# A change to a kernel

A Trainium2 kernel in Tile for eight cores. Each change is traced through the code before it is run; then its result is given, and at the end why.

## The inputs

From the reference program:

~~~python
D_MODEL = 1024
BATCH = 1
SEQ = 2048
DEPTH = 1
HEAD_DIM = D_MODEL // 16
ATTN_HEADS = 6
ATTN_WIDTH = ATTN_HEADS * HEAD_DIM
ATTN_PATTERNS = ((128, 1), (512, 4), (2048, 16))
HEADS_PER_PATTERN = ATTN_HEADS // len(ATTN_PATTERNS)
CONV_GROUPS = 4
CONV_WIDTH = CONV_GROUPS * HEAD_DIM
CONV_TAPS = 31
LRU_HEADS = 6
LRU_WIDTH = LRU_HEADS * HEAD_DIM
LRU_CONV_TAPS = 4
LRU_C = 8.0
MIX_WIDTH = ATTN_WIDTH + CONV_WIDTH + LRU_WIDTH
D_FF = 4 * D_MODEL
RMS_EPS = 1e-6
LN_EPS = 1e-5
Q0 = 0
K0 = Q0 + ATTN_WIDTH
V0 = K0 + ATTN_WIDTH
CA0 = V0 + ATTN_WIDTH
CG0 = CA0 + CONV_WIDTH
LG0 = CG0 + CONV_WIDTH
LX0 = LG0 + LRU_WIDTH
IN_COLS = LX0 + LRU_WIDTH
kernel_name = "hymba_style_conv_dilattn_rglru_block"
_drawn_inputs = setup_float32
def setup_float32(seed: int = 0) -> dict:
    key = jax.random.key(0)
    ks = jax.random.split(key, 20)
    n = jax.random.normal
    f32 = jnp.float32
    x = n(ks[0], (BATCH, SEQ, D_MODEL), f32)
    norm1_g = 1.0 + 0.02 * n(ks[1], (DEPTH, D_MODEL), f32)
    w_in = n(ks[2], (DEPTH, D_MODEL, IN_COLS), f32) * D_MODEL ** -0.5
    conv_dw_w = n(ks[3], (DEPTH, CONV_TAPS, CONV_WIDTH), f32) * CONV_TAPS ** -0.5
    conv_dw_b = 0.02 * n(ks[4], (DEPTH, CONV_WIDTH), f32)
    conv_ln_g = 1.0 + 0.02 * n(ks[5], (DEPTH, CONV_WIDTH), f32)
    conv_ln_b = 0.02 * n(ks[6], (DEPTH, CONV_WIDTH), f32)
    lru_conv_w = n(ks[7], (DEPTH, LRU_CONV_TAPS, LRU_WIDTH), f32) * LRU_CONV_TAPS ** -0.5
    lru_conv_b = 0.02 * n(ks[8], (DEPTH, LRU_WIDTH), f32)
    blk = LRU_WIDTH // LRU_HEADS
    lru_wa = n(ks[9], (DEPTH, LRU_HEADS, blk, blk), f32) * blk ** -0.5
    lru_ba = 0.02 * n(ks[10], (DEPTH, LRU_WIDTH), f32)
    lru_wx = n(ks[11], (DEPTH, LRU_HEADS, blk, blk), f32) * blk ** -0.5
    lru_bx = 0.02 * n(ks[12], (DEPTH, LRU_WIDTH), f32)
    a_c = jax.random.uniform(ks[13], (DEPTH, LRU_WIDTH), f32, 0.9, 0.999)
    a0 = a_c ** (1.0 / LRU_C)
    lru_lambda = jnp.log(a0) - jnp.log1p(-a0)
    w_out = n(ks[14], (DEPTH, MIX_WIDTH, D_MODEL), f32) * MIX_WIDTH ** -0.5
    norm2_g = 1.0 + 0.02 * n(ks[15], (DEPTH, D_MODEL), f32)
    w_up = n(ks[16], (DEPTH, D_MODEL, D_FF), f32) * D_MODEL ** -0.5
    w_down = n(ks[17], (DEPTH, D_FF, D_MODEL), f32) * D_FF ** -0.5
    final_g = 1.0 + 0.02 * n(ks[18], (D_MODEL,), f32)
    return {"x": x, "norm1_g": norm1_g, "w_in": w_in, "conv_dw_w": conv_dw_w, "conv_dw_b": conv_dw_b,
            "conv_ln_g": conv_ln_g, "conv_ln_b": conv_ln_b, "lru_conv_w": lru_conv_w, "lru_conv_b": lru_conv_b,
            "lru_wa": lru_wa, "lru_ba": lru_ba, "lru_wx": lru_wx, "lru_bx": lru_bx, "lru_lambda": lru_lambda,
            "w_out": w_out, "norm2_g": norm2_g, "w_up": w_up, "w_down": w_down, "final_g": final_g}
def setup_float32(seed=0):
    import zlib
    import numpy as np
    out = dict(_drawn_inputs(seed))
    spreads = {}
    factors = {'norm1_g': 5.126,
     'conv_dw_b': 31.836,
     'conv_ln_g': 59.464,
     'conv_ln_b': 64.0,
     'lru_ba': 21.866,
     'lru_bx': 43.41,
     'norm2_g': 10.456,
     'final_g': 25.334,
     'lru_conv_b': 5.156}
    for name, (base, spread) in spreads.items():
        noise = np.random.default_rng([zlib.crc32(name.encode()), seed]).standard_normal(out[name].shape)
        drawn = base * np.exp(spread * noise) if base else spread * noise
        out[name] = __import__('jax').numpy.asarray(drawn.astype(out[name].dtype))
    for name, factor in factors.items():
        out[name] = (out[name] * factor).astype(out[name].dtype)
    return out
def setup_inputs():
    return {k: jnp.asarray(v).astype(jnp.bfloat16) for k, v in setup_float32(0).items()}
~~~

## The kernel

This version passes the check below. Parts that the changes do not touch are left out, as marked.

~~~python
import numpy as np
import ml_dtypes
import concourse.bass as bass
import concourse.tile as tile
from concourse import mybir
from concourse.dve_ops import TENSOR_TENSOR_REDUCE_ADD_MIN
from concourse.kernels.custom_comms.mesh import (
    tile_mesh_allgather_device,
    tile_mesh_alltoall_device,
)
BF = mybir.dt.bfloat16
F32 = mybir.dt.float32
ACT = mybir.ActivationFunctionType
ALU = mybir.AluOpType
AX = mybir.AxisListType
GROUPS = [list(range(8))]
BIG = 1.0e30
D = 1024
def input_shard_spec():
    return {}
def _tables():
    p = np.arange(128)
    ident = np.eye(128, dtype=np.float32)
    nat = (p % 16) * 8 + p // 16
    perm = np.zeros((128, 128), np.float32)
    perm[p, nat] = 1.0
    def neg(dist, ok):
        return np.where(ok, -dist, -BIG).astype(np.float32)
    kk = np.arange(256)
    d1 = nat[:, None] + 128 - kk[None, :]
    t1 = np.zeros((2, 128, 2, 256), np.float32)
    for later in range(2):
        for a in range(2):
            t1[later, :, a] = neg(d1, (d1 >= 0) & (d1 <= 128) & ((kk >= 128) | (later + a > 0)))
    base = lambda a: 256 * (p % 8) + 128 * a + 8 * (p // 8)
    own = 8 * np.arange(256)
    t3 = np.zeros((128, 2, 256), np.float32)
    t2 = np.zeros((2, 128, 2, 512), np.float32)
    for a in range(2):
        dt = base(a)[:, None] - own[None, :]
        t3[:, a] = neg(dt // 16, (dt >= 0) & (dt % 16 == 0))
        for half in range(2):
            shift = 4 if half == 0 else -4
            d = np.concatenate([dt, dt - shift], axis=1)
            t2[half, :, a] = neg(d // 4, (d >= 0) & (d <= 512))
    flags = np.zeros((8, 128, 10), np.float32)
    for c in range(8):
        flags[c, :, 0] = -BIG if c == 0 else 0.0
        flags[c, :, 1] = 0.0 if c == 0 else 1.0
        if c > 0:
            flags[c, :, 2 + c - 1] = 1.0
    slopes = 2.0 ** (-8.0 * np.arange(1, 7) / 6)
    s = [float(slopes[h] * (1, 4, 16)[h // 2]) for h in range(6)]
    qs = np.zeros((128, 3), np.float32)
    for h in range(6):
        qs[(h % 2) * 64 : (h % 2) * 64 + 64, h // 2] = 0.125 / s[h]
    return ident, perm, t1, t2, t3, flags, s, qs
def kernel(tc, ins, outs):
    nc = tc.nc
    out = outs[0]
    bf = lambda a: np.ascontiguousarray(a).astype(ml_dtypes.bfloat16)
    ident_n, perm_n, t1_n, t2_n, t3_n, flags_n, slope, qs_n = _tables()
    i_ident = nc.inline_tensor(bf(ident_n), "c_ident")
    packed = np.concatenate(
        [np.tile(np.eye(32, dtype=np.float32), (4, 1)), perm_n, t3_n.reshape(128, 512)], axis=1
    )
    i_pack = nc.inline_tensor(bf(packed), "c_pack")
    i_t1 = nc.inline_tensor(bf(t1_n), "c_tone")
    i_t2 = nc.inline_tensor(bf(t2_n), "c_ttwo")
    flags_n = np.concatenate([flags_n, np.broadcast_to(qs_n, (8, 128, 3))], axis=2)
    i_flags = nc.inline_tensor(np.ascontiguousarray(flags_n), "c_flags")
    x = ins["x"][0]
# ... lines 73 to 79 left out
    with es:
        P = lambda name, bufs=1, **k: es.enter_context(tc.tile_pool(name=name, bufs=bufs, **k))
        cp = P("const")
# ... lines 83 to 87 left out
        M = lambda name, bufs=1, **k: mes.enter_context(tc.tile_pool(name=name, bufs=bufs, **k))
        xp = M("xraw", 5)
        wk = M("work", 2)
        big = M("big")
        pp = P("psum", 1, space=bass.MemoryType.PSUM)
        BANKS = {"z": 2, "S": 3, "pt": 2, "O": 1}
        def bank(dtype=F32, tag="z"):
            return pp.tile([128, 512 if dtype == F32 else 1024], dtype, name=f"bank_{tag}", tag=tag, bufs=BANKS[tag])
        ident = cp.tile([128, 128], BF, name="ident")
        rows1 = cp.tile([11, 128], BF, name="rows1")
        nc.scalar.dma_start(rows1[0:8, :], ins["norm1_g"][0].rearrange("(a b) -> a b", b=128))
        nc.scalar.dma_start(rows1[8:11, :], ins["lru_lambda"][0].rearrange("(a b) -> a b", b=128))
        nc.scalar.dma_start(ident[:], i_ident[:])
        xs_view = x.rearrange("(a p r) d -> r a p d", a=2, r=8)
        xn_view = x.rearrange("(b p) d -> b p d", p=128)
        def load_x(kind, a, dst=None):
            t = dst if dst is not None else xp.tile([128, D], BF, name="xr")
            if kind == "own":
                nc.sync.dma_start(t[:], xs_view[bass.ds(pid, 1), a][0])
            elif kind == "oth":
                nc.sync.dma_start(t[:], xs_view[bass.ds((pid + 4) % 8, 1), a][0])
            else:
                nc.sync.dma_start(t[:], xn_view[bass.ds((pid * 2 + (15 + a)) % 16, 1)][0])
            return t
# ... lines 112 to 114 left out
        E = mybir.EngineType
        manual.enter_context(tc.manual_schedule(engines={E.PE, E.Activation, E.DVE, E.Pool}))
        ps = bank(BF)
        nc.tensor.transpose(ps[:, 0:11], rows1[:], ident[0:11, 0:11])
        g1c = cp.tile([128, 11], F32, name="g1c")
        nc.vector.tensor_copy(g1c[:], ps[:, 0:11])
        der = cp.tile([128, 32], F32, name="der")
        hba, hbx, sp, nsp, hlg, hlb = (slice(0, 3), slice(3, 6), slice(6, 9), slice(9, 12), slice(12, 14), slice(14, 16))
        dc = lambda s, i: der[:, s.start + i : s.start + i + 1]
        lam = g1c[:, 8:11]
        tmpc = cp.tile([128, 16], F32, name="tmpc")
# ... lines 126 to 129 left out
        nhalf = cp.tile([128, 2], F32, name="nhalf")
        nc.vector.memset(nhalf[:], -0.5)
        rows = cp.tile([128, 128], BF, name="rows")
        nc.gpsimd.memset(rows[:], 0.0)
        cols = cp.tile([128, 128], F32, name="cols")
        col = {}
        at = 0
        fold = lambda nm: ins[nm][0].rearrange("(a b) -> a b", b=128)
        params = [
            ("cw", 62, ins["conv_dw_w"][0].rearrange("k (t b) -> (k t) b", b=128)),
            ("rw", 12, ins["lru_conv_w"][0].rearrange("k (t b) -> (k t) b", b=128)),
            ("rb", 3, fold("lru_conv_b")),
            ("ba", 3, fold("lru_ba")),
            ("bx", 3, fold("lru_bx")),
# ... lines 144 to 148 left out
        def load_rows(some):
            nonlocal at
            for nm, n, src in some:
                nc.gpsimd.dma_start(rows[at : at + n, :], src)
                col[nm] = at
                at += n + (2 if nm == "cw" else 0)
        load_rows(params[:3])
        C = lambda nm, i=0: cols[:, col[nm] + i : col[nm] + i + 1]
        w_qk = wp.tile([128, 8, 768], BF, name="w_qk", tag="w")
        w_vc = wp.tile([128, 8, 896], BF, name="w_vc", tag="w")
        w_lr = wp.tile([128, 8, 768], BF, name="w_lr", tag="w")
        nc.sync.dma_start(w_qk[:, :, 0:384], w_in[:, :, 0:384])
        flags = cp.tile([128, 13], F32, name="flags")
# ... lines 162 to 164 left out
        pack = cp.tile([128, 672], BF, name="pack")
        nc.sync.dma_start(pack[:], i_pack[:])
        id32 = pack[:, 0:32]
        perm = pack[:, 32:160]
        tb3 = pack[:, 160:672].rearrange("p (a k) -> p a k", a=2)
        xr_oth = [load_x("oth", a) for a in range(2)]
        nc.sync.dma_start(w_vc[:, :, 0:384], w_in[:, :, 768:1152])
        tb2 = cp.tile([128, 2, 512], BF, name="tb2")
        nc.sync.dma_start(tb2[:], i_t2[bass.ds(pid // 4, 1)][0])
        x_keep = [keep.tile([128, D], BF, name=f"xk{a}") for a in range(2)]
# ... lines 175 to 177 left out
        wab = cp.tile([128, 2, 3, 128], BF, name="wab")
        nc.vector.memset(wab[:], 0.0)
        for g, nm in enumerate(("lru_wa", "lru_wx")):
# ... lines 181 to 185 left out
        tb1 = cp.tile([128, 2, 256], BF, name="tb1")
# ... lines 187 to 189 left out
        w_o = wp.tile([128, 8, D], BF, name="w_o", tag="w")
        nc.sync.dma_start(w_o[:], w_out)
        w_u = []
        for j in range(4):
            t = wp.tile([128, 8, 1024], BF, name=f"w_u{j}", tag="w")
            nc.sync.dma_start(t[:], w_up[:, :, j * 1024 : (j + 1) * 1024])
            w_u.append(t)
        gf = cp.tile([128, D], BF, name="gf")
        nc.sync.dma_start(gf[:], ins["final_g"][:].partition_broadcast(128))
        ones = cp.tile([128, 128], BF, name="ones")
        nc.vector.memset(ones[:], 1.0 / 256)
        xT = big.tile([128, 8, 896], BF, name="xT")
        def rstd_of(ssq, eps=1e-6):
            v = sm_.tile([128, 1], F32, name="msq")
            r = sm_.tile([128, 1], F32, name="rstd")
            nc.gpsimd.tensor_scalar(v[:], ssq, 1.0 / D, eps, ALU.mult, ALU.add)
            nc.gpsimd.tensor_tensor(r[:], v[:], nhalf[:, 0:1], ALU.pow)
            return r
        def norm_of(xr):
            junk = wk.tile([128, D], BF, name="junk", bufs=1)
            ssq = sm_.tile([128, 1], F32, name="ssq")
            nc.scalar.activation(junk[:], xr[:], ACT.Square, accum_out=ssq[:])
            return xr, rstd_of(ssq[:])
        def flip(xr, r, c0):
            xn = wk.tile([128, D], BF, name="xn")
            nc.vector.tensor_scalar_mul(xn[:], xr[:], r[:])
            ps = bank(BF)
            for k in range(8):
                nc.tensor.transpose(ps[:, k * 128 : (k + 1) * 128], xn[:, k * 128 : (k + 1) * 128], ident[:])
            nc.vector.tensor_tensor(
                xT[:, :, c0 : c0 + 128],
                ps[:].rearrange("p (k t) -> p k t", k=8),
                g1c[:, 0:8].unsqueeze(2).broadcast_to([128, 8, 128]),
                ALU.mult,
            )
        def zT(w, c0, x0, n):
            ps = bank()
            for k in range(8):
                nc.tensor.matmul(ps[:, 0:n], w[:, k, c0 : c0 + 128], xT[:, k, x0 : x0 + n], start=k == 0, stop=k == 7)
            return ps
        def ztok(w, c0, n, x0):
            ps = bank()
            for k in range(8):
                nc.tensor.matmul(ps[:, 0:n], xT[:, k, x0 : x0 + 128], w[:, k, c0 : c0 + n], start=k == 0, stop=k == 7)
            return ps
        qT = [big.tile([128, 256], BF, name=f"qT{g}") for g in range(3)]
        kT = [big.tile([128, n], BF, name=f"kT{g}") for g, n in ((0, 384), (1, 512), (2, 256))]
        v_own = [big.tile([128, 256], BF, name=f"vo{a}") for a in range(2)]
        v_oth = [big.tile([128, 128], BF, name=f"vx{a}") for a in range(2)]
        v_nat = [big.tile([128, 128], BF, name=f"vn{a}") for a in range(3)]
        def make_q(g):
            ps = zT(w_qk, g * 128, 0 if g else 640, 256)
            if g:
                o_, i_ = qT[g][:].rearrange("p (a m s) -> p s a m", a=2, s=8), ps[:, 0:256].rearrange("p (s a m) -> p s a m", s=8, a=2)
            else:
                o_, i_ = qT[0][:].rearrange("p (a r m) -> p a m r", a=2, r=8), ps[:, 0:256].rearrange("p (a m r) -> p a m r", a=2, r=8)
            nc.scalar.activation(o_, i_, ACT.Identity, scale=qs[:, g : g + 1])
        def make_k(g, x0, n, o=0):
            ps = zT(w_qk, 384 + g * 128, x0, n)
            nc.scalar.copy(kT[g][:, o : o + n], ps[:, 0:n])
        def make_v(dst, c0, n, x0):
            ps = ztok(w_vc, c0, n, x0)
            nc.scalar.copy(dst[:], ps[:, 0:n])
        Y1 = big.tile([128, 2, 68], F32, name="Y1")
        Y23 = big.tile([128, 2, 2, 68], F32, name="Y23")
        Yr = big.tile([128, 2, 2, 68], F32, name="Yr")
        class Unit:
            O = None
            def __init__(self, g, a, h, keys, vals, tb, Y):
                self.g, self.a, self.h, self.keys, self.vals, self.tb, self.Y = g, a, h, keys, vals, tb, Y
                self.W, self.lo = len(vals) * 128, h * 64
            def scores(self):
                g, W, h, lo, Y = self.g, self.W, self.h, self.lo, self.Y
                S = bank(tag="S")
                nc.tensor.matmul(
                    S[:, 0:W],
                    qT[g][lo : lo + 64, self.a * 128 : (self.a + 1) * 128],
                    kT[g][lo : lo + 64, self.keys : self.keys + W],
                    start=True,
                    stop=True,
                )
                nc.vector.custom_op(
                    TENSOR_TENSOR_REDUCE_ADD_MIN,
                    out=S[:, 0:W],
                    in0=S[:, 0:W],
                    in1=self.tb,
                    s0=3.0e38,
                    s1=-slope[2 * g + h],
                    accum_out=Y[:, 66 + h : 67 + h],
                )
                self.pr = wk.tile([128, 512], BF, name="pr", bufs=3)
                nc.scalar.activation(
                    self.pr[:, 0:W],
                    S[:, 0:W],
                    ACT.Exp,
                    scale=-1.0,
                    bias=Y[:, 66 + h : 67 + h],
                    accum_out=Y[:, 64 + h : 65 + h],
                )
            def turn(self):
                pt = bank(BF, tag="pt")
                for b in range(self.W // 128):
                    nc.tensor.transpose(pt[:, b * 128 : (b + 1) * 128], self.pr[:, b * 128 : (b + 1) * 128], ident[:])
                self.pT = wk.tile([128, 512], BF, name="pT", bufs=3)
                nc.vector.tensor_copy(self.pT[:, 0 : self.W], pt[:, 0 : self.W])
            def values(self):
                if self.h == 0:
                    Unit.O = bank(tag="O")
                O, lo, vals = Unit.O, self.lo, self.vals
                for b, v in enumerate(vals):
                    nc.tensor.matmul(
                        O[:, lo : lo + 64],
                        self.pT[:, b * 128 : (b + 1) * 128],
                        v[:, lo : lo + 64],
                        start=b == 0,
                        stop=b == len(vals) - 1,
                    )
                if self.h == 1:
                    nc.scalar.copy(self.Y[:, 0:64].bitcast(BF), O[:, 0:128])
        U = []
# ... lines 310 to 316 left out
        for a in range(2):
            for h in range(2):
                U.append(Unit(0, a, h, a * 128, [v_nat[a][:], v_nat[a + 1][:]], tb1[:, a, :], Y1[:, a, :]))
        def step(i):
            if i >= 3:
                U[i - 3].values()
            if 2 <= i <= len(U) + 1:
                U[i - 2].turn()
            if i < len(U):
                U[i].scores()
        nx = [norm_of(xr_own[a]) for a in range(2)]
        nc.scalar.activation(tmpc[:, 9:12], tmpc[:, 6:9], ACT.Ln, bias=1.0)
        nc.scalar.activation(tmpc[:, 12:15], tmpc[:, 9:12], ACT.Exp)
        load_rows(params[3:])
        for a in range(2):
            flip(*nx[a], a * 128)
        nc.vector.tensor_tensor(tmpc[:, 0:3], tmpc[:, 0:3], tmpc[:, 9:12], ALU.add)
        nc.vector.tensor_scalar_mul(der[:, sp], tmpc[:, 0:3], 4.0)
        nc.vector.tensor_scalar_mul(der[:, nsp], tmpc[:, 0:3], -4.0)
# ... lines 336 to 339 left out
        step(0)
        make_q(1)
        make_k(1, 0, 256)
        step(1)
        flip(*no[0], 256)
        make_v(v_own[0], 128, 256, 0)
        flip(*no[1], 384)
        step(2)
        make_v(v_own[1], 128, 256, 128)
        nn = [norm_of(xr_nat[0])]
        make_k(1, 256, 256, 256)
        step(3)
        nn += [norm_of(xr_nat[1])]
        make_v(v_oth[0], 128, 128, 256)
        make_v(v_oth[1], 128, 128, 384)
        step(4)
        nn += [norm_of(xr_nat[2])]
        flip(*nn[0], 512)
        flip(*nn[1], 640)
        step(5)
        ps = bank(BF)
        nc.tensor.transpose(ps[:, 0:128], rows[:], ident[:])
        nc.vector.tensor_copy(cols[:], ps[:, 0:128])
        g2b = cols[:, col["g2"] : col["g2"] + 8]
        flip(*nn[2], 768)
        step(6)
        mixT = keep.tile([128, 8, 256], BF, name="mixT")
        xr = big.tile([128, 3, 260], BF, name="xrl")
        u = big.tile([128, 3, 256], BF, name="ul")
        av = big.tile([128, 3, 256], F32, name="av")
        bv = big.tile([128, 3, 256], F32, name="bv")
        gg = big.tile([128, 3, 256], BF, name="gg")
        carry = big.tile([128, 6], F32, name="carry")
        every = big.tile([128, 8, 6], F32, name="every")
        sumr = big.tile([128, 3], F32, name="sumr")
        q2 = big.tile([128, 3, 256], F32, name="q2")
        hh = q2
        wv = big.tile([128, 3, 256], BF, name="wv")
        def lru_in(t):
            ps = zT(w_lr, 384 + t * 128, 636, 260)
            nc.scalar.copy(xr[:, t, :], ps[:, 0:260])
            nc.vector.tensor_scalar(xr[:, t, 0:4], xr[:, t, 0:4], flags[:, 1:2], None, ALU.mult)
        def lru_conv(t):
            ps = bank()
            for k in range(4):
                nc.tensor.matmul(ps[:, 0:256], drw[:, k * 3 + t, :], xr[:, t, 1 + k : 257 + k], start=k == 0, stop=k == 3)
            nc.vector.tensor_scalar(u[:, t, :], ps[:, 0:256], C("rb", t), None, ALU.add)
        def lru_gates(t):
            ps = bank()
            for g in range(2):
                nc.tensor.matmul(ps[:, g * 256 : (g + 1) * 256], wab[:, g, t, :], u[:, t, :], start=True, stop=True)
            th = wk.tile([128, 2, 256], F32, name="th")
            nc.scalar.activation(th[:, 0, :], ps[:, 0:256], ACT.Tanh, scale=0.5, bias=dc(hba, t), accum_out=sumr[:, t : t + 1])
            nc.scalar.activation(av[:, t, :], th[:, 0, :], ACT.Exp, scale=dc(nsp, t), bias=dc(nsp, t))
            ty = wk.tile([128, 256], F32, name="ty", tag="f1", bufs=5)
            nc.scalar.activation(ty[:], th[:, 0, :], ACT.Tanh, scale=dc(sp, t), bias=dc(sp, t))
            nc.scalar.activation(th[:, 1, :], ps[:, 256:512], ACT.Tanh, scale=0.5, bias=dc(hbx, t))
            a2 = wk.tile([128, 256], F32, name="a2", tag="f1", bufs=5)
            nc.vector.tensor_tensor(a2[:], av[:, t, :], av[:, t, :], ALU.mult)
            nc.vector.scalar_tensor_tensor(q2[:, t, :], a2[:], 1.0, ty[:], ALU.add, ALU.mult)
            nc.vector.scalar_tensor_tensor(wv[:, t, :], th[:, 1, :], 1.0, u[:, t, :], ALU.add, ALU.mult)
        def lru_gate(t):
            ps = zT(w_lr, t * 128, 640, 256)
            ge = wk.tile([128, 256], F32, name="ge", tag="f1", bufs=5)
            nc.scalar.activation(ge[:], ps[:, 0:256], ACT.Square)
            nc.vector.tensor_scalar(ge[:], ge[:], 0.044715, 1.0, ALU.mult, ALU.add)
            nc.vector.tensor_tensor(ge[:], ge[:], ps[:, 0:256], ALU.mult)
            nc.scalar.activation(ge[:], ge[:], ACT.Tanh, scale=0.7978845608028654)
            nc.vector.scalar_tensor_tensor(gg[:, t, :], ge[:], 1.0, ps[:, 0:256], ALU.add, ALU.mult)
        uc2 = big.tile([128, 2, 292], BF, name="uc2")
        ucv = big.tile([128, 2, 256], BF, name="ucv")
        usq = big.tile([128, 2, 256], BF, name="usq")
        u4 = big.tile([128, 4, 2, 288], BF, name="u4")
        nc.vector.memset(uc2[:, :, 288:292], 0.0)
        def glu(t):
            pg = zT(w_vc, 640 + t * 128, 608, 288)
            th = wk.tile([128, 288], F32, name="thc")
            nc.scalar.activation(th[:], pg[:, 0:288], ACT.Tanh, scale=0.5)
            pa = zT(w_vc, 384 + t * 128, 608, 288)
            nc.vector.scalar_tensor_tensor(uc2[:, t, 0:288], th[:], 1.0, pa[:, 0:288], ALU.add, ALU.mult)
            nc.vector.tensor_scalar(uc2[:, t, 0:32], uc2[:, t, 0:32], flags[:, 1:2], None, ALU.mult)
        def lru_local():
            nc.scalar.activation(q2[:], q2[:], ACT.Sqrt, scale=0.25)
            for t in range(3):
                nc.vector.tensor_tensor(bv[:, t, :], q2[:, t, :], wv[:, t, :], ALU.mult)
                nc.vector.tensor_tensor_scan(hh[:, t, :], av[:, t, :], bv[:, t, :], 0.0, ALU.mult, ALU.add)
                nc.vector.tensor_copy(carry[:, 3 + t : 4 + t], hh[:, t, 255:256])
            tile_mesh_allgather_device(tc, every[:], carry[:], "R p f -> S p R f", replica_groups=GROUPS, stream="lru")
        def conv_taps():
            hcw = cp.tile([128, 64], BF, name="hcw")
            nc.vector.tensor_scalar_mul(hcw[:], cols[:, col["cw"] : col["cw"] + 64], 0.5)
            ps = bank()
            for g in range(8):
                taps = hcw[:].rearrange("p (q s t) -> p t s q", q=8, s=4)[:, g // 4]
                for s_ in range(4):
                    nc.tensor.matmul(
                        ps[s_ * 32 : s_ * 32 + 32, g * 8 : g * 8 + 8],
                        ident[:, (g % 4) * 32 : (g % 4) * 32 + 32],
                        taps[:, s_, :],
                        start=True,
                        stop=True,
                        tile_position=(0, s_ * 32),
                    )
            wc4 = cp.tile([128, 64], BF, name="wc4")
            nc.vector.tensor_copy(wc4[:], ps[:, 0:64])
            dcw = big.tile([128, 64, 32], BF, name="dcw")
            nc.vector.tensor_tensor(
                dcw[:], id32.unsqueeze(1).broadcast_to([128, 64, 32]), wc4[:].unsqueeze(2).broadcast_to([128, 64, 32]), ALU.mult
            )
            return dcw
        def spread(t):
            for g in range(4):
                ps = bank()
                for s_ in range(4):
                    nc.tensor.matmul(
                        ps[s_ * 32 : s_ * 32 + 32, 0:288],
                        ident[:, g * 32 : g * 32 + 32],
                        uc2[:, t, s_ : 288 + s_],
                        start=True,
                        stop=True,
                        tile_position=(0, s_ * 32),
                    )
                if g % 2:
                    nc.scalar.copy(u4[:, g, t, :], ps[:, 0:288])
                else:
                    nc.vector.tensor_copy(u4[:, g, t, :], ps[:, 0:288])
        def depthwise(t):
            ps = bank()
            for q in range(8):
                for g in range(4):
                    nc.tensor.matmul(
                        ps[g * 32 : g * 32 + 32, 0:256],
                        dcw[:, (t * 4 + g) * 8 + q, :],
                        u4[:, g, t, 2 + 4 * q : 258 + 4 * q],
                        start=q == 0,
                        stop=q == 7,
                        tile_position=(0, g * 32),
                    )
            nc.scalar.activation(ucv[:, t, :], ps[:, 0:256], ACT.Identity, bias=C("cb", t))
            nc.scalar.activation(usq[:, t, :], ps[:, 0:256], ACT.Square, bias=C("cb", t))
        def weigh():
            nm = big.tile([128, 2, 3, 2], F32, name="nm")
            lw = big.tile([128, 2, 3, 2], F32, name="lw")
            nc.vector.tensor_copy(nm[:, :, 0, :], Y1[:, :, 66:68])
            nc.vector.tensor_copy(lw[:, :, 0, :], Y1[:, :, 64:66])
            nc.vector.tensor_copy(nm[:, :, 1:3, :], Yr[:, :, :, 66:68])
            nc.vector.tensor_copy(lw[:, :, 1:3, :], Yr[:, :, :, 64:66])
            mn = big.tile([128, 2, 2], F32, name="mn")
            nc.vector.tensor_reduce(mn[:], nm[:].rearrange("p a g h -> p a h g"), axis=AX.X, op=ALU.min)
            nc.vector.tensor_tensor(nm[:], mn[:].unsqueeze(2).broadcast_to([128, 2, 3, 2]), nm[:], ALU.subtract)
            nc.scalar.activation(nm[:], nm[:], ACT.Exp)
            return nm, mn, lw
        def gather_heads(nm, mn, lw):
            nc.vector.tensor_tensor(lw[:], lw[:], nm[:], ALU.mult)
            nc.vector.reduce_sum(mn[:], lw[:].rearrange("p a g h -> p a h g"), axis=AX.X)
            nc.vector.reciprocal(mn[:], mn[:])
            nc.vector.tensor_tensor(nm[:], nm[:], mn[:].unsqueeze(2).broadcast_to([128, 2, 3, 2]), ALU.mult)
            ya = big.tile([128, 2, 3, 128], BF, name="ya")
            for a in range(2):
                for g in range(3):
                    src = (Y1[:, a, 0:64] if g == 0 else Yr[:, a, g - 1, 0:64]).bitcast(BF)
                    nc.vector.tensor_tensor(
                        ya[:, a, g, :].rearrange("p (h d) -> p h d", h=2),
                        src.rearrange("p (h d) -> p h d", h=2),
                        nm[:, a, g, :].unsqueeze(2).broadcast_to([128, 2, 64]),
                        ALU.mult,
                    )
                ps = bank(BF)
                for g in range(3):
                    nc.tensor.transpose(ps[:, g * 128 : (g + 1) * 128], ya[:, a, g, :], perm)
                nc.scalar.copy(mixT[:, 0:3, a * 128 : (a + 1) * 128], ps[:, 0:384].rearrange("p (g t) -> p g t", g=3))
        drw = cp.tile([128, 12, 128], BF, name="drw")
        def lru_taps(i):
            nc.vector.tensor_tensor(
                drw[:, i * 6 : i * 6 + 6, :],
                ident[:].unsqueeze(1).broadcast_to([128, 6, 128]),
                cols[:, col["rw"] + i * 6 : col["rw"] + i * 6 + 6].unsqueeze(2).broadcast_to([128, 6, 128]),
                ALU.mult,
            )
        lru_in(0)
        step(7)
        lru_taps(0)
        lru_in(1)
        U[5].values()
        U[6].turn()
        lru_taps(1)
        lru_in(2)
        U[6].values()
        U[7].turn()
        for s_, nm in ((hba, "ba"), (hbx, "bx"), (hlg, "lg"), (hlb, "lb")):
            n = s_.stop - s_.start
            nc.vector.tensor_scalar_mul(der[:, s_], cols[:, col[nm] : col[nm] + n], 0.5)
        for t in range(3):
            lru_conv(t)
# ... lines 534 to 541 left out
        make_q(0)
        make_k(0, 512, 384)
        lru_gates(0)
# ... lines 545 to 547 left out
        U[9].scores()
        lru_gates(1)
        glu(0)
        U[8].turn()
        U[10].scores()
        lru_gates(2)
        glu(1)
        U[8].values()
        U[9].turn()
        U[11].scores()
        dcw = conv_taps()
        U[9].values()
        U[10].turn()
        lru_gate(0)
        spread(0)
        U[10].values()
        U[11].turn()
        lru_gate(1)
        U[11].values()
        lru_gate(2)
        sm = sm_.tile([128, 3], F32, name="sm")
# ... lines 569 to 571 left out
        nm, mn, lw = weigh()
        spread(1)
        lru_local()
        depthwise(0)
        depthwise(1)
        gather_heads(nm, mn, lw)
        psm = bank()
        psq = bank()
        for t in range(2):
# ... lines 581 to 583 left out
        mus = wk.tile([128, 256], F32, name="mus", tag="f1", bufs=5)
        nc.scalar.activation(mus[:], psm[:, 0:256], ACT.Square)
        var = wk.tile([128, 256], F32, name="var", tag="f1", bufs=5)
        nc.vector.tensor_tensor(var[:], psq[:, 0:256], mus[:], ALU.subtract)
        nc.vector.tensor_scalar(var[:], var[:], 0.0, 1e-5, ALU.max, ALU.add)
        nc.scalar.activation(var[:], var[:], ACT.Sqrt)
        rs = wk.tile([128, 256], F32, name="rs", tag="f1", bufs=5)
        nc.vector.reciprocal(rs[:], var[:])
        for t in range(2):
            e = wk.tile([128, 256], F32, name="lne", tag="f1", bufs=5)
# ... lines 594 to 596 left out
            th = wk.tile([128, 256], F32, name="thl", tag="f1", bufs=5)
            nc.scalar.activation(th[:], e[:], ACT.Tanh)
            nc.vector.scalar_tensor_tensor(mixT[:, 3 + t, :], th[:], 1.0, e[:], ALU.add, ALU.mult)
        hs = big.tile([128, 8], F32, name="hs")
        hin = big.tile([128, 3], F32, name="hin")
        for t in range(3):
            nc.vector.tensor_tensor_scan(hs[:], every[:, :, t], every[:, :, 3 + t], 0.0, ALU.mult, ALU.add)
            sel = sm_.tile([128, 8], F32, name="sel")
# ... lines 605 to 609 left out
        for j in range(4):
            t = wp.tile([128, 8, D], BF, name=f"w_d{j}", tag="w")
# ... lines 612 to 616 left out
        x2 = [fp.tile([128, D], F32, name=f"x2{a}") for a in range(2)]
        x2T = fp.tile([128, 8, 256], BF, name="x2T")
        rsq = fp.tile([128, 2], F32, name="rsq")
        acc = {(a, h): bank(tag=("S", "S", "pt", "pt")[a * 2 + h]) for a in range(2) for h in range(2)}
# ... lines 621 to 630 left out
        for a in range(2):
# ... lines 632 to 634 left out
            xb = f2p.tile([128, D], BF, name="xn")
# ... lines 636 to 645 left out
            junk = f2p.tile([128, D], BF, name="junk")
            ssq = sm_.tile([128, 1], F32, name="ssq")
# ... lines 648 to 651 left out
        ffT = fp.tile([128, 32, 256], BF, name="ffT")
        for f2 in range(16):
            ps = bank(tag="zS"[f2 // 2 % 2])
            for s_ in range(2):
                f = f2 * 2 + s_
                for k in range(8):
# ... lines 658 to 664 left out
            rl = f2p.tile([128, 512], BF, name="rl")
            nc.scalar.activation(rl[:], ps[:], ACT.Relu)
            nc.vector.tensor_tensor(ffT[:, f2 * 2 : f2 * 2 + 2, :].rearrange("p f t -> p (f t)"), rl[:], rl[:], ALU.mult)
        for a in range(2):
            po = [bank(tag="S" if a else "pt") for _ in range(2)]
# ... lines 670 to 678 left out
            ss = sm_.tile([128, 2], F32, name="ss2")
            junk = f2p.tile([128, D], BF, name="junk")
# ... lines 681 to 684 left out
            ssq = sm_.tile([128, 1], F32, name="ssq")
            nc.vector.tensor_tensor(ssq[:], ss[:, 0:1], ss[:, 1:2], ALU.add)
            r = rstd_of(ssq[:])
            yo = f2p.tile([128, D], BF, name="yo")
            nc.vector.scalar_tensor_tensor(yo[:], x2[a][:], r[:], gf[:], ALU.mult, ALU.mult)
            rec = fp.tile([128, 8, D], BF, name=f"rec{a}")
# ... lines 691 to 693 left out
~~~

## The check

Each version is built for the chip and then run in the instruction-level simulator with its race detector on. The run must end, and the outputs must be finite and agree with the reference within bounds. A version can fail by a data race, a semaphore race, a deadlock, NaN or inf, wrong values, a read of memory that it has not written, or a refusal by the build. The simulator fills memory that was never written with NaN and refuses most reads of bytes that still belong to an earlier tile. Tile gives a tile its slot at its first write; tiles of one tag take their slots in the order in which the code first writes them, while other ready work may be reordered; a deadlock over slots is found when the kernel is built.

## Change 1, to the kernel above

~~~diff
--- before.py
+++ after.py
@@ -62,9 +62,10 @@
     ident_n, perm_n, t1_n, t2_n, t3_n, flags_n, slope, qs_n = _tables()
     i_ident = nc.inline_tensor(bf(ident_n), "c_ident")
     packed = np.concatenate(
-        [np.tile(np.eye(32, dtype=np.float32), (4, 1)), perm_n, t3_n.reshape(128, 512)], axis=1
+        [perm_n, t3_n.reshape(128, 512)], axis=1
     )
     i_pack = nc.inline_tensor(bf(packed), "c_pack")
+    i_id32 = nc.inline_tensor(bf(np.tile(np.eye(32, dtype=np.float32), (4, 1))), "c_idsmall")
     i_t1 = nc.inline_tensor(bf(t1_n), "c_tone")
     i_t2 = nc.inline_tensor(bf(t2_n), "c_ttwo")
     flags_n = np.concatenate([flags_n, np.broadcast_to(qs_n, (8, 128, 3))], axis=2)
@@ -90,14 +91,22 @@
         wk = M("work", 2)
         big = M("big")
         pp = P("psum", 1, space=bass.MemoryType.PSUM)
-        BANKS = {"z": 2, "S": 3, "pt": 2, "O": 1}
+        BANKS = {"z": 4, "S": 2}
         def bank(dtype=F32, tag="z"):
             return pp.tile([128, 512 if dtype == F32 else 1024], dtype, name=f"bank_{tag}", tag=tag, bufs=BANKS[tag])
+        turned = pp.tile([128, 2, 512], BF, name="turned")
+        summed = pp.tile([128, 4, 128], F32, name="summed")
         ident = cp.tile([128, 128], BF, name="ident")
         rows1 = cp.tile([11, 128], BF, name="rows1")
         nc.scalar.dma_start(rows1[0:8, :], ins["norm1_g"][0].rearrange("(a b) -> a b", b=128))
         nc.scalar.dma_start(rows1[8:11, :], ins["lru_lambda"][0].rearrange("(a b) -> a b", b=128))
         nc.scalar.dma_start(ident[:], i_ident[:])
+        rows2 = cp.tile([76, 128], BF, name="rows2")
+        nc.gpsimd.memset(rows2[:], 0.0)
+        nc.scalar.dma_start(rows2[0:62, :], ins["conv_dw_w"][0].rearrange("k (t b) -> (k t) b", b=128))
+        nc.scalar.dma_start(rows2[64:76, :], ins["lru_conv_w"][0].rearrange("k (t b) -> (k t) b", b=128))
+        id32 = cp.tile([128, 32], BF, name="id32")
+        nc.scalar.dma_start(id32[:], i_id32[:])
         xs_view = x.rearrange("(a p r) d -> r a p d", a=2, r=8)
         xn_view = x.rearrange("(b p) d -> b p d", p=128)
         def load_x(kind, a, dst=None):
@@ -129,15 +138,50 @@
         nc.scalar.activation(tmpc[:, 6:9], tmpc[:, 6:9], ACT.Exp, scale=-1.0)
         nhalf = cp.tile([128, 2], F32, name="nhalf")
         nc.vector.memset(nhalf[:], -0.5)
-        rows = cp.tile([128, 128], BF, name="rows")
-        nc.gpsimd.memset(rows[:], 0.0)
-        cols = cp.tile([128, 128], F32, name="cols")
+        ps = bank(BF)
+        nc.tensor.transpose(ps[:, 0:76], rows2[:], ident[0:76, 0:76])
+        hcw = cp.tile([128, 64], BF, name="hcw")
+        nc.vector.tensor_scalar_mul(hcw[:], ps[:, 0:64], 0.5)
+        rw = cp.tile([128, 12], BF, name="rw")
+        nc.vector.tensor_copy(rw[:], ps[:, 64:76])
+        ps = bank()
+        for g in range(8):
+            taps = hcw[:].rearrange("p (q s t) -> p t s q", q=8, s=4)[:, g // 4]
+            for s_ in range(4):
+                nc.tensor.matmul(
+                    ps[s_ * 32 : s_ * 32 + 32, g * 8 : g * 8 + 8],
+                    ident[:, (g % 4) * 32 : (g % 4) * 32 + 32],
+                    taps[:, s_, :],
+                    start=True,
+                    stop=True,
+                    tile_position=(0, s_ * 32),
+                )
+        wc4 = cp.tile([128, 64], BF, name="wc4")
+        nc.vector.tensor_copy(wc4[:], ps[:, 0:64])
+        dcw = big.tile([128, 64, 32], BF, name="dcw")
+        drw = cp.tile([128, 12, 128], BF, name="drw")
+        def conv_taps(i):
+            sl = slice(i * 16, i * 16 + 16)
+            nc.vector.tensor_tensor(
+                dcw[:, sl, :],
+                id32[:].unsqueeze(1).broadcast_to([128, 16, 32]),
+                wc4[:, sl].unsqueeze(2).broadcast_to([128, 16, 32]),
+                ALU.mult,
+            )
+        def lru_taps(i):
+            sl = slice(i * 4, i * 4 + 4)
+            nc.vector.tensor_tensor(
+                drw[:, sl, :],
+                ident[:].unsqueeze(1).broadcast_to([128, 4, 128]),
+                rw[:, sl].unsqueeze(2).broadcast_to([128, 4, 128]),
+                ALU.mult,
+            )
+        rows = cp.tile([24, 128], BF, name="rows")
+        cols = cp.tile([128, 24], F32, name="cols")
         col = {}
         at = 0
         fold = lambda nm: ins[nm][0].rearrange("(a b) -> a b", b=128)
         params = [
-            ("cw", 62, ins["conv_dw_w"][0].rearrange("k (t b) -> (k t) b", b=128)),
-            ("rw", 12, ins["lru_conv_w"][0].rearrange("k (t b) -> (k t) b", b=128)),
             ("rb", 3, fold("lru_conv_b")),
             ("ba", 3, fold("lru_ba")),
             ("bx", 3, fold("lru_bx")),
@@ -151,8 +195,8 @@
             for nm, n, src in some:
                 nc.gpsimd.dma_start(rows[at : at + n, :], src)
                 col[nm] = at
-                at += n + (2 if nm == "cw" else 0)
-        load_rows(params[:3])
+                at += n
+        load_rows(params[:4])
         C = lambda nm, i=0: cols[:, col[nm] + i : col[nm] + i + 1]
         w_qk = wp.tile([128, 8, 768], BF, name="w_qk", tag="w")
         w_vc = wp.tile([128, 8, 896], BF, name="w_vc", tag="w")
@@ -162,11 +206,10 @@
         nc.sync.dma_start(flags[:], i_flags[bass.ds(pid, 1)][0])
         qs = flags[:, 10:13]
         nc.sync.dma_start(w_qk[:, :, 384:768], w_in[:, :, 384:768])
-        pack = cp.tile([128, 672], BF, name="pack")
+        pack = cp.tile([128, 640], BF, name="pack")
         nc.sync.dma_start(pack[:], i_pack[:])
-        id32 = pack[:, 0:32]
-        perm = pack[:, 32:160]
-        tb3 = pack[:, 160:672].rearrange("p (a k) -> p a k", a=2)
+        perm = pack[:, 0:128]
+        tb3 = pack[:, 128:640].rearrange("p (a k) -> p a k", a=2)
         xr_oth = [load_x("oth", a) for a in range(2)]
         nc.sync.dma_start(w_vc[:, :, 0:384], w_in[:, :, 768:1152])
         tb2 = cp.tile([128, 2, 512], BF, name="tb2")
@@ -254,8 +297,9 @@
         Y23 = big.tile([128, 2, 2, 68], F32, name="Y23")
         Yr = big.tile([128, 2, 2, 68], F32, name="Yr")
         class Unit:
-            O = None
+            n_out = 0
             def __init__(self, g, a, h, keys, vals, tb, Y):
+                self.n = len(U)
                 self.g, self.a, self.h, self.keys, self.vals, self.tb, self.Y = g, a, h, keys, vals, tb, Y
                 self.W, self.lo = len(vals) * 128, h * 64
             def scores(self):
@@ -287,15 +331,15 @@
                     accum_out=Y[:, 64 + h : 65 + h],
                 )
             def turn(self):
-                pt = bank(BF, tag="pt")
+                pt = turned[:, self.n % 2, :]
                 for b in range(self.W // 128):
                     nc.tensor.transpose(pt[:, b * 128 : (b + 1) * 128], self.pr[:, b * 128 : (b + 1) * 128], ident[:])
                 self.pT = wk.tile([128, 512], BF, name="pT", bufs=3)
                 nc.vector.tensor_copy(self.pT[:, 0 : self.W], pt[:, 0 : self.W])
             def values(self):
                 if self.h == 0:
-                    Unit.O = bank(tag="O")
-                O, lo, vals = Unit.O, self.lo, self.vals
+                    Unit.n_out += 1
+                O, lo, vals = summed[:, Unit.n_out % 4, :], self.lo, self.vals
                 for b, v in enumerate(vals):
                     nc.tensor.matmul(
                         O[:, lo : lo + 64],
@@ -324,45 +368,46 @@
                 U[i - 2].turn()
             if i < len(U):
                 U[i].scores()
+        conv_taps(0)
         nx = [norm_of(xr_own[a]) for a in range(2)]
         nc.scalar.activation(tmpc[:, 9:12], tmpc[:, 6:9], ACT.Ln, bias=1.0)
         nc.scalar.activation(tmpc[:, 12:15], tmpc[:, 9:12], ACT.Exp)
-        load_rows(params[3:])
+        load_rows(params[4:])
         for a in range(2):
             flip(*nx[a], a * 128)
-        nc.vector.tensor_tensor(tmpc[:, 0:3], tmpc[:, 0:3], tmpc[:, 9:12], ALU.add)
-        nc.vector.tensor_scalar_mul(der[:, sp], tmpc[:, 0:3], 4.0)
-        nc.vector.tensor_scalar_mul(der[:, nsp], tmpc[:, 0:3], -4.0)
         make_q(2)
         no = [norm_of(xr_oth[0])]
         make_k(2, 0, 256)
         no += [norm_of(xr_oth[1])]
+        conv_taps(1)
+        conv_taps(2)
         step(0)
         make_q(1)
+        conv_taps(3)
+        nc.vector.tensor_tensor(tmpc[:, 0:3], tmpc[:, 0:3], tmpc[:, 9:12], ALU.add)
+        nc.vector.tensor_scalar_mul(der[:, sp], tmpc[:, 0:3], 4.0)
+        nc.vector.tensor_scalar_mul(der[:, nsp], tmpc[:, 0:3], -4.0)
         make_k(1, 0, 256)
         step(1)
         flip(*no[0], 256)
         make_v(v_own[0], 128, 256, 0)
+        step(2)
         flip(*no[1], 384)
-        step(2)
         make_v(v_own[1], 128, 256, 128)
         nn = [norm_of(xr_nat[0])]
+        step(3)
         make_k(1, 256, 256, 256)
-        step(3)
         nn += [norm_of(xr_nat[1])]
         make_v(v_oth[0], 128, 128, 256)
         make_v(v_oth[1], 128, 128, 384)
         step(4)
+        flip(*nn[0], 512)
         nn += [norm_of(xr_nat[2])]
-        flip(*nn[0], 512)
+        step(5)
         flip(*nn[1], 640)
-        step(5)
-        ps = bank(BF)
-        nc.tensor.transpose(ps[:, 0:128], rows[:], ident[:])
-        nc.vector.tensor_copy(cols[:], ps[:, 0:128])
-        g2b = cols[:, col["g2"] : col["g2"] + 8]
+        step(6)
         flip(*nn[2], 768)
-        step(6)
+        step(7)
         mixT = keep.tile([128, 8, 256], BF, name="mixT")
         xr = big.tile([128, 3, 260], BF, name="xrl")
         u = big.tile([128, 3, 256], BF, name="ul")
@@ -383,7 +428,7 @@
             ps = bank()
             for k in range(4):
                 nc.tensor.matmul(ps[:, 0:256], drw[:, k * 3 + t, :], xr[:, t, 1 + k : 257 + k], start=k == 0, stop=k == 3)
-            nc.vector.tensor_scalar(u[:, t, :], ps[:, 0:256], C("rb", t), None, ALU.add)
+            nc.scalar.activation(u[:, t, :], ps[:, 0:256], ACT.Identity, bias=C("rb", t))
         def lru_gates(t):
             ps = bank()
             for g in range(2):
@@ -395,7 +440,7 @@
             nc.scalar.activation(ty[:], th[:, 0, :], ACT.Tanh, scale=dc(sp, t), bias=dc(sp, t))
             nc.scalar.activation(th[:, 1, :], ps[:, 256:512], ACT.Tanh, scale=0.5, bias=dc(hbx, t))
             a2 = wk.tile([128, 256], F32, name="a2", tag="f1", bufs=5)
-            nc.vector.tensor_tensor(a2[:], av[:, t, :], av[:, t, :], ALU.mult)
+            nc.scalar.activation(a2[:], av[:, t, :], ACT.Square)
             nc.vector.scalar_tensor_tensor(q2[:, t, :], a2[:], 1.0, ty[:], ALU.add, ALU.mult)
             nc.vector.scalar_tensor_tensor(wv[:, t, :], th[:, 1, :], 1.0, u[:, t, :], ALU.add, ALU.mult)
         def lru_gate(t):
@@ -419,34 +464,11 @@
             nc.vector.scalar_tensor_tensor(uc2[:, t, 0:288], th[:], 1.0, pa[:, 0:288], ALU.add, ALU.mult)
             nc.vector.tensor_scalar(uc2[:, t, 0:32], uc2[:, t, 0:32], flags[:, 1:2], None, ALU.mult)
         def lru_local():
-            nc.scalar.activation(q2[:], q2[:], ACT.Sqrt, scale=0.25)
             for t in range(3):
                 nc.vector.tensor_tensor(bv[:, t, :], q2[:, t, :], wv[:, t, :], ALU.mult)
                 nc.vector.tensor_tensor_scan(hh[:, t, :], av[:, t, :], bv[:, t, :], 0.0, ALU.mult, ALU.add)
                 nc.vector.tensor_copy(carry[:, 3 + t : 4 + t], hh[:, t, 255:256])
             tile_mesh_allgather_device(tc, every[:], carry[:], "R p f -> S p R f", replica_groups=GROUPS, stream="lru")
-        def conv_taps():
-            hcw = cp.tile([128, 64], BF, name="hcw")
-            nc.vector.tensor_scalar_mul(hcw[:], cols[:, col["cw"] : col["cw"] + 64], 0.5)
-            ps = bank()
-            for g in range(8):
-                taps = hcw[:].rearrange("p (q s t) -> p t s q", q=8, s=4)[:, g // 4]
-                for s_ in range(4):
-                    nc.tensor.matmul(
-                        ps[s_ * 32 : s_ * 32 + 32, g * 8 : g * 8 + 8],
-                        ident[:, (g % 4) * 32 : (g % 4) * 32 + 32],
-                        taps[:, s_, :],
-                        start=True,
-                        stop=True,
-                        tile_position=(0, s_ * 32),
-                    )
-            wc4 = cp.tile([128, 64], BF, name="wc4")
-            nc.vector.tensor_copy(wc4[:], ps[:, 0:64])
-            dcw = big.tile([128, 64, 32], BF, name="dcw")
-            nc.vector.tensor_tensor(
-                dcw[:], id32.unsqueeze(1).broadcast_to([128, 64, 32]), wc4[:].unsqueeze(2).broadcast_to([128, 64, 32]), ALU.mult
-            )
-            return dcw
         def spread(t):
             for g in range(4):
                 ps = bank()
@@ -508,29 +530,22 @@
                 for g in range(3):
                     nc.tensor.transpose(ps[:, g * 128 : (g + 1) * 128], ya[:, a, g, :], perm)
                 nc.scalar.copy(mixT[:, 0:3, a * 128 : (a + 1) * 128], ps[:, 0:384].rearrange("p (g t) -> p g t", g=3))
-        drw = cp.tile([128, 12, 128], BF, name="drw")
-        def lru_taps(i):
-            nc.vector.tensor_tensor(
-                drw[:, i * 6 : i * 6 + 6, :],
-                ident[:].unsqueeze(1).broadcast_to([128, 6, 128]),
-                cols[:, col["rw"] + i * 6 : col["rw"] + i * 6 + 6].unsqueeze(2).broadcast_to([128, 6, 128]),
-                ALU.mult,
-            )
-        lru_in(0)
-        step(7)
         lru_taps(0)
-        lru_in(1)
+        glu(0)
         U[5].values()
         U[6].turn()
+        lru_in(0)
         lru_taps(1)
-        lru_in(2)
         U[6].values()
         U[7].turn()
+        ps = bank(BF)
+        nc.tensor.transpose(ps[:, 0:24], rows[:], ident[0:24, 0:24])
+        nc.vector.tensor_copy(cols[:], ps[:, 0:24])
+        g2b = cols[:, col["g2"] : col["g2"] + 8]
         for s_, nm in ((hba, "ba"), (hbx, "bx"), (hlg, "lg"), (hlb, "lb")):
             n = s_.stop - s_.start
             nc.vector.tensor_scalar_mul(der[:, s_], cols[:, col[nm] : col[nm] + n], 0.5)
-        for t in range(3):
-            lru_conv(t)
+        lru_in(1)
         U[7].values()
         tile_mesh_alltoall_device(
             tc,
@@ -539,27 +554,33 @@
             "R (m S) f -> S (R m) f",
             replica_groups=GROUPS,
         )
+        lru_taps(2)
+        lru_in(2)
+        glu(1)
+        lru_conv(0)
         make_q(0)
         make_k(0, 512, 384)
-        lru_gates(0)
+        lru_conv(1)
+        lru_conv(2)
         U[8].scores()
         for a in range(3):
             make_v(v_nat[a], 0, 128, 512 + a * 128)
+        lru_gates(0)
         U[9].scores()
+        spread(0)
+        U[8].turn()
         lru_gates(1)
-        glu(0)
-        U[8].turn()
         U[10].scores()
-        lru_gates(2)
-        glu(1)
+        spread(1)
         U[8].values()
         U[9].turn()
+        lru_gates(2)
         U[11].scores()
-        dcw = conv_taps()
+        depthwise(0)
         U[9].values()
         U[10].turn()
         lru_gate(0)
-        spread(0)
+        depthwise(1)
         U[10].values()
         U[11].turn()
         lru_gate(1)
@@ -569,12 +590,6 @@
         nc.vector.tensor_scalar(sm[:], sumr[:], 256.0, None, ALU.add)
         nc.vector.tensor_tensor(sm[:], sm[:], der[:, nsp], ALU.mult)
         nc.scalar.activation(carry[:, 0:3], sm[:], ACT.Exp)
-        nm, mn, lw = weigh()
-        spread(1)
-        lru_local()
-        depthwise(0)
-        depthwise(1)
-        gather_heads(nm, mn, lw)
         psm = bank()
         psq = bank()
         for t in range(2):
@@ -583,10 +598,13 @@
             nc.tensor.matmul(psq[:, 0:256], ones[:], usq[:, t, :], start=t == 0, stop=t == 1)
         mus = wk.tile([128, 256], F32, name="mus", tag="f1", bufs=5)
         nc.scalar.activation(mus[:], psm[:, 0:256], ACT.Square)
+        nm, mn, lw = weigh()
+        nc.scalar.activation(q2[:], q2[:], ACT.Sqrt, scale=0.25)
         var = wk.tile([128, 256], F32, name="var", tag="f1", bufs=5)
         nc.vector.tensor_tensor(var[:], psq[:, 0:256], mus[:], ALU.subtract)
         nc.vector.tensor_scalar(var[:], var[:], 0.0, 1e-5, ALU.max, ALU.add)
         nc.scalar.activation(var[:], var[:], ACT.Sqrt)
+        lru_local()
         rs = wk.tile([128, 256], F32, name="rs", tag="f1", bufs=5)
         nc.vector.reciprocal(rs[:], var[:])
         for t in range(2):
@@ -597,6 +615,7 @@
             th = wk.tile([128, 256], F32, name="thl", tag="f1", bufs=5)
             nc.scalar.activation(th[:], e[:], ACT.Tanh)
             nc.vector.scalar_tensor_tensor(mixT[:, 3 + t, :], th[:], 1.0, e[:], ALU.add, ALU.mult)
+        gather_heads(nm, mn, lw)
         hs = big.tile([128, 8], F32, name="hs")
         hin = big.tile([128, 3], F32, name="hin")
         for t in range(3):
@@ -617,7 +636,7 @@
         x2 = [fp.tile([128, D], F32, name=f"x2{a}") for a in range(2)]
         x2T = fp.tile([128, 8, 256], BF, name="x2T")
         rsq = fp.tile([128, 2], F32, name="rsq")
-        acc = {(a, h): bank(tag=("S", "S", "pt", "pt")[a * 2 + h]) for a in range(2) for h in range(2)}
+        acc = {(a, h): bank(tag="SSzz"[a * 2 + h]) for a in range(2) for h in range(2)}
         for part in ((0, 1, 2), (3, 4), (5, 6, 7)):
             for a, h in acc:
                 for k in part:
@@ -651,7 +670,7 @@
         manual.close()
         ffT = fp.tile([128, 32, 256], BF, name="ffT")
         for f2 in range(16):
-            ps = bank(tag="zS"[f2 // 2 % 2])
+            ps = bank(tag="z")
             for s_ in range(2):
                 f = f2 * 2 + s_
                 for k in range(8):
@@ -666,7 +685,7 @@
             nc.scalar.activation(rl[:], ps[:], ACT.Relu)
             nc.vector.tensor_tensor(ffT[:, f2 * 2 : f2 * 2 + 2, :].rearrange("p f t -> p (f t)"), rl[:], rl[:], ALU.mult)
         for a in range(2):
-            po = [bank(tag="S" if a else "pt") for _ in range(2)]
+            po = [bank(tag="S" if a else "z") for _ in range(2)]
             for f in range(32):
                 for h in range(2):
                     nc.tensor.matmul(
~~~

### Trace

1. The hunks in diff order:
 - `packed` loses its 32 identity columns, and `i_id32` is a new inline tensor.
 - `BANKS` becomes z 4 and S 2, with fixed PSUM tiles `turned` and `summed`. `rows2` (76 rows) and `id32` are new, loaded on the scalar queue.
 - `rows` becomes `[24, 128]`, its memset goes, and `cols` becomes 24 wide. `hcw`, `rw`, `wc4`, `dcw` and `drw` are built early, and `conv_taps` and `lru_taps` are split in pieces.
 - `load_rows` drops the gap after "cw"; the params split is now `[:4]` and `[4:]`.
 - `pack` is 640 wide, with `perm` and `tb3` at new offsets.
 - `Unit.turn` uses `turned[:, self.n % 2, :]`; `values` uses `summed[:, Unit.n_out % 4, :]`.
 - The order of steps, flips and projections changes. The `der` lines move.
 - `lru_conv` and `a2` move to ACT. The `q2` Sqrt leaves `lru_local`.
 - The `rows` transpose becomes 24 wide and moves later. The gate, glu, spread, depthwise and gather calls move.
 - `acc`, `ps` and `po` use tags S and z.

2. PSUM space. `turned` is 2 x 512 x 2 = 2048 bytes, one bank; `summed` is 4 x 128 x 4 = 2048 bytes, one bank. With z 4 and S 2 the sum is 8 banks. It fits exactly.

3. Do the two halves of `turned` collide, PE writing half 1 while DVE copies half 0? They are one tensor in one bank, so Tile's per-bank tracking orders the two engines even on disjoint columns. U0 takes half 0, U1 half 1, U2 half 0 again, whose earlier `tensor_copy` was already issued. The 2-byte transposes overwrite and never accumulate, so cleared written-bits lose nothing.

4. Can a `start=True` in `summed` break another slot's sum? The Trainium skill (PSUM) states that a first matmul clears the bits of the whole bank in its quadrants, keeping data. In `values`, all blocks of one head run from `start` to `stop` before the next group, on PE in order. With W = 512, four matmuls finish before head 1 starts. No group is open when bits clear. `n_out` goes 1, 2, 3, 0, and the ACT copy of a slot is ordered with later writes to the bank. Sound.

5. `rows2`. The memset covers 76 rows, then DMAs fill 0:62 and 64:76; rows 62 and 63 stay zero. The transpose writes `ps[:, 0:76]`; `hcw` takes 0:64 and `rw` 64:76, which match. `wc4` is copied before `dcw` pieces 0:16, 16:32, 32:48 and 48:64. `lru_taps` covers 0:4, 4:8 and 8:12, all before `lru_conv(0)`, which reads `k * 3 + t` up to 11. Complete.

6. `rows` is now `[24, 128]` with no memset. Who writes all 24 rows? The DMAs in `load_rows` write `rows[at : at + n]` from `at = 0`. The printed entries are rb, ba and bx: 3 + 3 + 3 = 9. Lines 144 to 148 are left out, so the rest is fixed from use: `C("cb", t)` for two t, `lg` and `lb` at the widths of `hlg` and `hlb` (2 each), and `g2` at 8.

7. Could an unseen entry supply one more row? The remaining vectors of the inputs are conv_dw_b, conv_ln_g and conv_ln_b (256 wide, 2 rows each) and norm2_g (1024 wide, 8 rows). That is 14, and 9 + 14 = 23. lru_lambda and norm1_g are in `rows1`, and final_g goes to `gf`. Five hidden lines hold four such entries and the closing bracket. The DMAs therefore fill rows 0 to 22. In the old code the count was 64 + 12 + 23 = 99 of 128, and `nc.gpsimd.memset(rows[:], 0.0)` covered the remainder. The new code removes that line for `rows` and puts a memset only on `rows2`.

8. Is row 23 read? `nc.tensor.transpose(ps[:, 0:24], rows[:], ident[0:24, 0:24])` reads all 24 partitions, and `tensor_copy(cols[:], ps[:, 0:24])` carries column 23 on. Nothing uses `cols[:, 23]`, yet the transpose still reads 128 elements that no instruction wrote. The simulator has NaN there. The Trainium skill (TensorE) describes the transpose as a matmul with an identity, so a NaN could also reach other columns through products with zero. Either way the read comes first.

9. Step order for data. `step(3)` runs `U[0].values()` after both `v_own` tiles are written; `step(4)` scores U4 after `make_k(1, 256, 256, 256)`; `step(7)` uses `v_oth`, written before `step(4)`. These assume that the hidden unit list starts with the four units of pattern 2, which the placement of `make_q(2)` before `step(0)` supports. `glu(0)` and `lru_in(0)` follow the flip to column 768. `spread` follows `glu` for each t, and `depthwise` follows `spread`. `cols` is copied before `lru_conv(0)` reads `C("rb", t)`.

10. Slots. `psm` and `psq` hold two of four z slots while `gather_heads` rotates through the others, with its reads issued before reuse. `acc` holds two S and two z; two z remain for the left-out transposes, which cannot be checked. `po` for a = 0 takes z after the feed-forward tiles are read. No cycle is visible.

11. ACT forms. `lru_conv` on ACT takes PSUM in with a `[128, 1]` bias, and `a2` by Square equals the product. The `q2` Sqrt precedes the scan that writes `hh` over `q2`. The `der` lines for `sp` and `nsp` precede `lru_gates(0)`. All legal.

12. Weighing. The shared PSUM tiles, the reordering and the tap tables close. The certain fault on every schedule is row 23 of `rows`: 23 rows written, 24 transposed, the covering memset gone. The forecast is that the run stops on a read of never-written memory at that transpose; a report as NaN on the way is the nearest alternative.

Verdict before the run: it reads memory that it has not written, or goes out of bounds (chance of passing: 9 in 100).

### Result

The version produced NaN or inf.

~~~text
concourse.bass_interp.WorkerFailure: Worker process crashed during simulation: 1 (exit code 1), 2 (exit code 1), 3 (exit code 1), 4 (exit code 1), 5 (exit code 1), 6 (exit code 1), 7 (exit code 1), 8 (exit code 1)
Worker 1 raised bass_rust.NonfiniteError: bank_z_653 has 128 nan elements, 4.166666666666666%
(The other workers' errors are in this exception's `raised`, and on stderr.)
~~~

## Trying a fix

Steps 7 and 8 found this fault. `bank_z_653` is the bank behind `ps[:, 0:24]`: 128 x 24 = 3072 elements, and its 128 nan elements are 4.1667 percent, one value per partition, which matches row 23 of `rows`, left unwritten once its memset was removed.

~~~diff
--- before.py
+++ after.py
@@ -178,4 +178,5 @@
             )
         rows = cp.tile([24, 128], BF, name="rows")
+        nc.gpsimd.memset(rows[:], 0.0)
         cols = cp.tile([128, 24], F32, name="cols")
         col = {}
~~~

The memset gives row 23 a zero before any parameter DMA, and Tile orders the overlapping DMAs after it, so all 24 transposed rows are written. `rows2` already has such a memset. No space or PSUM slot is added, and `cols` keeps its 24 columns. The remaining risk is a fault later in the reordered code that this stop hid, in the shared PSUM tiles or the slot order; the build has already accepted that order. Chance of passing: 87 in 100.

The patched version passed the check.

The pass confirms that writing all 24 rows of `rows` removes the stop and that no later fault was hidden behind it; the patched version was not run on a chip. The patch cures the fault, since row 23 now holds zeros. It gives up only the removal of that memset: one small Pool instruction ahead of the `load_rows` DMAs. Transposing only the filled rows is another place to mend.

## Why change 1 failed

The rule that decides the case comes from the stated check: the simulator fills memory that was never written with NaN. A transpose reads every row of its operand, whether or not its column is used later. Before the change, 97 of the 128 transposed rows were filled by DMAs, and `nc.gpsimd.memset(rows[:], 0.0)` covered the rest, the two-row gap after "cw" included. On a chip row 23 would hold leftover bytes; no printed line uses column 23, but nothing shown settles whether a NaN among those bytes would stay in that column.

The trace in hindsight. Steps 6 to 8 decided it. Step 12's "the run stops on a read of never-written memory" is false: the message is a `NonfiniteError`, the alternative that the step named next. Step 8's aside that NaN "could also reach other columns" did not happen here: the bad elements make up one column. Step 10's "hold two of four z slots while `gather_heads` rotates" is false: the changed code calls `gather_heads` after the layer-norm loop, past the printed reads of `psm` and `psq`. Step 7 inferred the hidden entries from widths; a single bad column agrees with its 23. Step 7's 99 for the old code counts the two-row gap after "cw", which no DMA filled; the DMAs filled 97. Step 5's "up to 11" is false of `lru_conv(0)`, which reads 0, 3, 6 and 9; 11 is read by `lru_conv(2)`, also after the last `lru_taps`. Step 1's list of tables "built early" is false of `drw`: only its `cp.tile` call moves up, and `lru_taps(0)` first writes it after `step(7)`. Steps 9 and 10 rested partly on left-out lines. The patched version keeps the rest of the change and passes, so nothing else in it failed the check.

To carry over. When a change shrinks a staging tile and drops the memset that covered its unfilled rows, add up the rows the DMAs fill and compare the sum with the rows the transpose reads.
